# A change to a kernel

A Trainium2 kernel in Tile for eight cores. Each change is traced through the code before it is run; then its result is given, and at the end why.

## The inputs

From the reference program:

~~~python
D_MODEL = 1024
BATCH = 1
SEQ = 512
DEPTH = 1
CTX_LEN = 256
GRID_W = 64
GLA_HEADS = 4
GLA_DK = 128
GLA_DV = 256
GLA_RANK = 16
GLA_TAU = 16.0
GLA_CHUNK = 64
GLA_QK = GLA_HEADS * GLA_DK
GLA_V = GLA_HEADS * GLA_DV
RET_HEADS = 4
RET_DK = 128
RET_DV = 256
RET_CHUNK = 128
RET_QK = RET_HEADS * RET_DK
RET_V = RET_HEADS * RET_DV
ROPE_BASE = 10000.0
N_GROUPS = 4
EXPERTS_PER_GROUP = 8
N_EXPERTS = N_GROUPS * EXPERTS_PER_GROUP
TOP_K = 2
EXPERT_FF = 256
MOE_BLOCK = 128
NORM_EPS = 1e-6
IN_SPLITS = (GLA_QK, GLA_QK, GLA_V, GLA_V, GLA_RANK, GLA_RANK,
             RET_QK, RET_QK, RET_V, RET_V, D_MODEL, D_MODEL)
IN_WIDTH = sum(IN_SPLITS)
kernel_name = 'hybrid_gla_retention_hmoe_dit_block'
_drawn_inputs = setup_float32
def setup_float32(seed: int = 0) -> dict:
    key = jax.random.key(0)
    ks = jax.random.split(key, 24)
    def nrm(k, shape, scale):
        return jax.random.normal(k, shape, jnp.float32) * scale
    D = D_MODEL
    return {
        'x': nrm(ks[0], (BATCH, SEQ, D), 1.0),
        'c': nrm(ks[1], (BATCH, D), 1.0),
        'ctx': nrm(ks[2], (BATCH, CTX_LEN, D), 1.0),
        'c_ctx': nrm(ks[3], (D,), 1.0),
        'w_ada': nrm(ks[4], (DEPTH, D, 6 * D), D ** -0.5),
        'b_ada': nrm(ks[5], (DEPTH, 6 * D), 0.02),
        'norm_mix': 1.0 + nrm(ks[6], (DEPTH, D), 0.05),
        'norm_ffn': 1.0 + nrm(ks[7], (DEPTH, D), 0.05),
        'w_in': nrm(ks[8], (DEPTH, D, IN_WIDTH), D ** -0.5),
        'gla_lr_w': nrm(ks[9], (DEPTH, 2, GLA_RANK, GLA_QK), GLA_RANK ** -0.5),
        'gla_lr_b': nrm(ks[10], (DEPTH, 2, GLA_QK), 0.1),
        'gla_norm': 1.0 + nrm(ks[11], (DEPTH, GLA_DV), 0.05),
        'w_branch_gla': nrm(ks[12], (DEPTH, GLA_V, D), GLA_V ** -0.5),
        'w_branch_ret': nrm(ks[13], (DEPTH, RET_V, D), RET_V ** -0.5),
        'w_out': nrm(ks[14], (DEPTH, D, D), D ** -0.5),
        'w_router_group': nrm(ks[15], (DEPTH, D, N_GROUPS), D ** -0.5),
        'b_router_group': nrm(ks[16], (DEPTH, N_GROUPS), 0.01),
        'w_router_expert': nrm(ks[17], (DEPTH, D, N_EXPERTS), D ** -0.5),
        'b_router_expert': nrm(ks[18], (DEPTH, N_EXPERTS), 0.01),
        'w_expert_gate': nrm(ks[19], (DEPTH, N_EXPERTS, D, EXPERT_FF), D ** -0.5),
        'w_expert_up': nrm(ks[20], (DEPTH, N_EXPERTS, D, EXPERT_FF), D ** -0.5),
        'w_expert_down': nrm(ks[21], (DEPTH, N_EXPERTS, EXPERT_FF, D), EXPERT_FF ** -0.5),
        'norm_final': 1.0 + nrm(ks[22], (D,), 0.05),
    }
def setup_float32(seed=0):
    import zlib
    import numpy as np
    out = dict(_drawn_inputs(seed))
    spreads = {}
    factors = {'b_router_group': 5.789, 'b_router_expert': 2.854, 'gla_lr_b': 2.741}
    for name, (base, spread) in spreads.items():
        noise = np.random.default_rng([zlib.crc32(name.encode()), seed]).standard_normal(out[name].shape)
        drawn = base * np.exp(spread * noise) if base else spread * noise
        out[name] = __import__('jax').numpy.asarray(drawn.astype(out[name].dtype))
    for name, factor in factors.items():
        out[name] = (out[name] * factor).astype(out[name].dtype)
    return out
def setup_inputs():
    return {k: jnp.asarray(v).astype(jnp.bfloat16) for k, v in setup_float32(0).items()}
~~~

## The kernel

This version passes the check below. Parts that the changes do not touch are left out, as marked.

~~~python
import math
from contextlib import ExitStack
import ml_dtypes
import numpy as np
import concourse.bass as bass
from concourse import mybir
BF = mybir.dt.bfloat16
F32 = mybir.dt.float32
U16 = mybir.dt.uint16
F16 = mybir.dt.float16
ACT = mybir.ActivationFunctionType
ALU = mybir.AluOpType
AX = mybir.AxisListType
GROUPS = [list(range(8))]
EPS = 1e-6
def input_shard_spec():
    return {}
def _tables():
    p = np.arange(128)
    f = np.zeros((128, 320), np.float32)
    f[:, 0:128] = np.eye(128)
    same = (p[:, None] // 64 == p[None, :] // 64) & (p[:, None] % 32 == p[None, :] % 32)
    f[:, 128:256] = same / 1024.0
    f[:, 256:320] = (p[:, None] // 64 * 32 + p[:, None] % 32 == p[None, 0:64]) / 1024.0
    b = np.zeros((128, 1412), np.float32)
    b[:, 0:128] = np.eye(128)
    perm = np.zeros((128, 128))
    for m in range(128):
        if m % 64 < 32:
            perm[m + 32, m] = -1.0
        else:
            perm[m - 32, m] = 1.0
    b[:, 128:256] = perm
    b[:, 256:384] = p[:, None] < p[None, :]
    b[:, 384:512] = p[None, :] < p[:, None]
    for m in range(128):
        b[m // 32 % 2, 1156 + m] = 1.0
        b[2 + m // 32 % 2, 1284 + m] = 1.0
    b[0:32, 512:640] = p[0:32, None] == p[None, :] % 32
    for v in range(4):
        for m in range(128):
            o = 4 * v + 2 * (m // 32 % 2)
            b[o:o + 2, 640 + v * 128 + m] = 1.0
    for c in range(4):
        b[4 + 2 * c:6 + 2 * c, 1152 + c] = 1.0
    rope = np.zeros((2, 128, 2, 512), np.float32)
    rope[0, :, 0, :] = 1.0
    t = np.arange(512)
    inv = 10000.0 ** (-np.arange(32, dtype=np.float32) / 32)
    for m in range(128):
        pos = (t // 64) if m < 64 else (t % 64)
        ang = pos.astype(np.float32) * inv[m % 32]
        rope[1, m, 0, :] = np.cos(ang)
        rope[1, m, 1, :] = np.sin(ang)
    core = np.zeros((8, 128, 4), np.float32)
    for r in range(8):
        h = r % 4
        if r < 4:
            core[r, :, 0] = 1.0
        else:
            core[r, :, 1] = 1.0
            for d, base in enumerate((-5.0, -5.5)):
                lg = math.log1p(-(2.0 ** (base - h))) * 16.0
                core[r, :, 2 + d] = lg - math.log(-math.expm1(lg))
    io = np.zeros((128, 516), np.float16)
    io[:, 0:512] = np.arange(1, 513)
    io[:, 512:516] = 1 + 128 * np.arange(4)
    return f, b.astype(ml_dtypes.bfloat16), rope.astype(ml_dtypes.bfloat16), core, io
def kernel(tc, ins, outs):
    nc = tc.nc
    with ExitStack() as es:
        _body(tc, nc, ins, outs, es)
def _body(tc, nc, ins, outs, es):
    V, A, P, T, S = nc.vector, nc.scalar, nc.gpsimd, nc.tensor, nc.sync
    keep = es.enter_context(tc.sbuf_pool(name="keep", bufs=1))
    work = es.enter_context(tc.sbuf_pool(name="wk", bufs=2))
    psum = es.enter_context(tc.psum_pool(name="ps", bufs=1))
    cnt = [0]
    SHARE = {
        "x": "m8a", "wa2": "m8a", "weu1": "m8a",
        "hT": "m8b", "H2": "m8b", "R": "m8b", "wvg": "m8c", "wed0": "m8c",
        "oT0": "m8d", "xg": "m8d", "F": "m8d", "oT1": "m8e", "GG": "m8e",
        "wo0": "m8f", "Y": "m8f", "wo1": "m8g", "part": "m8g",
        "xc": "m4a", "sgate": "m4a", "wa1": "m4b", "wm": "m4b", "th": "m4c", "St": "m4c",
        "w_k": "m2a", "hl": "m2a", "w_q": "m2b", "h2": "m2b", "rope": "m2c", "hf": "m2c", "vl": "m2d", "h2T": "m2d", "dg4": "m2d",
        "AT": "m1a", "h2b": "m1a", "lrl": "m1f", "a2h": "m2a", "of": "m1b", "pkc": "m1b", "dg2": "m1b", "shb": "m2c", "lr512": "m1g", "osrc1": "m1g", "lr256": "m1h", "osrc2": "m1h", "oS1": "m1d", "nr4": "m1d", "dum": "m1c", "ysrc": "m1c",
    }
    WTAG = {"da": ("f512", 5), "dm": ("f512", 5), "xx": ("f512", 5), "r0": ("f512", 5), "ru": ("f512", 5), "a2": ("f512", 5),
            "nj": ("sqj", 2), "sqj": ("sqj", 2), "yg": ("f256", 3), "sil": ("f256", 3), "nb": ("f256", 3)}
    def sb(shape, dt=BF, name=None):
        cnt[0] += 1
        n = name or f"t{cnt[0]}"
        return keep.tile(shape, dt, name=n, tag=SHARE.get(n, n))
    kp = sb
    def wk(shape, dt=BF, tag="w"):
        cnt[0] += 1
        tg, bufs = WTAG.get(tag, (tag, 2))
        return work.tile(shape, dt, name=f"{tag}{cnt[0]}", tag=tg, bufs=bufs)
    def ps(shape, dt=F32, tag="ch"):
        cnt[0] += 1
        return psum.tile(shape, dt, name=f"ps{cnt[0]}", tag=tag, bufs={"ch": 4, "kq": 2, "pj": 2}[tag])
    SYNC = mybir.DependencyInfo(mybir.DependencyClass.Sync, mybir.DependencyReason.DATA)
    ORDER = mybir.DependencyInfo(mybir.DependencyClass.NoSync, mybir.DependencyReason.DATA)
    def after(inst, *deps, kind=SYNC):
        for d in deps:
            tc.add_manual_dep(inst.ins, d.ins.name, kind)
        return inst
    chain = []
    def load(out, in_, *deps, lag=4):
        d = S.dma_start(out=out, in_=in_)
        if len(chain) >= lag:
            after(d, chain[-lag])
        after(d, *deps)
        chain.append(d)
        if pend:
            after(S.dma_start(out=pend[0][0], in_=pend[0][1]), d, kind=ORDER)
            pend.pop(0)
        return d
    pend = []
    A.preload_act_table_set("natural_log_exp_and_others")
# ... lines 121 to 129 left out
    A.dma_start(out=ct[:, 0], in_=ins["c"][0].rearrange("(p k) -> p k", k=8))
    A.dma_start(out=ct[:, 1], in_=ins["c_ctx"][:].rearrange("(p k) -> p k", k=8))
    cb = kp([128, 1412], name="cb")
    A.dma_start(out=cb[:, 0:128], in_=d_b[:, 0:128])
    ident = cb[:, 0:128]
    dum = kp([128, 512], name="dum")
    P.memset(dum[:], 0.0)
    def warm(n, *deps):
        p = ps([128, 512], tag="pj")
        for _ in range(n):
            after(T.matmul(p[:], lhsT=dum[:, 0:128], rhs=dum[:], start=True, stop=True), *deps, kind=ORDER)
# ... lines 141 to 152 left out
    x = sb([128, 4, 1024], name="x")
    def xload(i, n=1):
        return S.dma_start(out=x[:, i:i + n], in_=ins["x"][0, i * 128:(i + n) * 128].rearrange("(t p) d -> p t d", p=128))
    xload(0)
# ... lines 157 to 164 left out
    P.memset(eps[:], EPS)
    def rsqrt_a(out, in_, n, scale=1.0):
        t = wk([128, n], F32, tag=f"rs{n}")
        A.activation(out=t[:], in_=in_, func=ACT.Ln, bias=eps[:], scale=scale)
        return A.activation(out=out, in_=t[:], func=ACT.Exp, scale=-0.5)
    def rsqrt(out, in_, n, scale=None):
        t = wk([128, n], F32, tag=f"rs{n}")
        if scale is None:
            V.tensor_scalar(out=t[:], in0=in_, scalar1=EPS, scalar2=None, op0=ALU.add)
        else:
            V.tensor_scalar(out=t[:], in0=in_, scalar1=scale, scalar2=EPS, op0=ALU.mult, op1=ALU.add)
        P.tensor_tensor(out=out, in0=t[:], in1=mhalf[:, 0:n], op=ALU.pow)
    def exchange(dst, src, pat, kind, sizes=None):
        with tc.collective(replica_groups=GROUPS, shared_outs=[dst], sems=1) as cc:
            (recv,) = cc.sems
            n = cc.remote_dma_broadcast_einops(dst, src, remote_sem=recv, **{kind: pat}, **({"sizes": sizes} if sizes else {}))
            cc.wait_inc(recv, n, acquire=[dst])
    ctf = ct[:].rearrange("p a b -> p (a b)")
    ec = sb([128, 16], F32, name="ec")
    A.activation(out=ec[:], in_=ctf, func=ACT.Exp, scale=-1.0)
    V.tensor_scalar(out=ec[:], in0=ec[:], scalar1=1.0, scalar2=None, op0=ALU.add)
    V.reciprocal(ec[:], ec[:])
    scf = sb([128, 2, 8], F32, name="scf")
    V.tensor_tensor(out=scf[:].rearrange("p a b -> p (a b)"), in0=ec[:], in1=ctf, op=ALU.mult)
    sct = sb([128, 4, 8], name="sct")
    V.tensor_copy(sct[:, 0:2], scf[:])
    V.tensor_tensor(out=sct[:, 2:4], in0=scf[:], in1=sct[:, 0:2], op=ALU.subtract)
# ... lines 192 to 200 left out
    V.tensor_tensor(out=a1[:], in0=pa[:, :, 0:2], in1=bt[:].unsqueeze(2).to_broadcast([128, 2, 2]), op=ALU.add)
# ... lines 202 to 211 left out
    ami = V.scalar_tensor_tensor(out=am[:], in0=g16[:, 8:16, :], scalar=1.0, in1=vt[:, 0:8].unsqueeze(2).to_broadcast([128, 8, 2]), op0=ALU.add, op1=ALU.mult)
    def small(out, in_, *deps):
        return after(S.dma_start(out=out, in_=in_), *(deps or (ami,)))
    chain.append(after(xload(2, 2), a1i))
    def wcols(off, n, dst):
        load(dst, w_in[:, bass.ds(off, n)].rearrange("(k p) c -> p k c", p=128), ami)
    wlr = sb([128, 8, 32], name="wlr")
# ... lines 219 to 234 left out
    def build_h(tiles, cc, hT, eng):
# ... lines 236 to 250 left out
        W = nt * 128
# ... lines 252 to 254 left out
                    ptp = ps([128, 2, W], tag=("kq", "pj", "ch", "ch")[k // 2])
                pt = ptp[:, k % 2]
            else:
                pt = ps([128, W], tag=("kq", "pj", "ch", "ch")[k % 4])[:]
# ... lines 259 to 270 left out
    for j in range(2):
        load(wa2[:, 4 * j:4 * j + 4], w_ada[:, bass.ds(2048 + pid * 512, 512)].rearrange("(p k) c -> p k c", k=8)[:, 4 * j:4 * j + 4])
    def late_small(out, in_):
        pend.append((out, in_))
    ba2 = sb([2, 512], name="ba2")
# ... lines 276 to 290 left out
    nr4 = kp([4, 512], name="nr4")
# ... lines 292 to 295 left out
    io = kp([128, 516], F16, name="io")
# ... lines 297 to 304 left out
    for j in range(4):
        load(wo[j // 2][:, 2 * (j % 2):2 * (j % 2) + 2, :], ins["w_out"][0, j * 256:j * 256 + 256].rearrange("(k p) c -> p k c", p=128))
    def expert_load(nm, dst, e):
        load(dst, ins[nm][0, bass.ds(pid + 8 * e, 1)].rearrange("o (k p) c -> p (o k) c", p=128))
    weg = sb([128, 4, 8, 256], name="weg")
    weu = [sb([128, 2, 8, 256], name="weu0"), None]
    wed = [None, sb([128, 2, 2, 1024], name="wed1")]
# ... lines 312 to 320 left out
    V.tensor_scalar(out=gwm[:], in0=pgw[:], scalar1=isg, scalar2=None, op0=ALU.mult)
    bz = sb([128, 2], F32, name="bz")
    V.scalar_tensor_tensor(out=bz[:], in0=vt[:, 8:10], scalar=isg, in1=core[:, 2:4], op0=ALU.mult, op1=ALU.add)
    gn = sb([128, 2], F32, name="gn")
    V.tensor_scalar(out=gn[:], in0=vt[:, 10:12], scalar1=isg, scalar2=isr, op0=ALU.mult, op1=ALU.add)
    def projT(w, h, W, m=128, dep=None, tag="pj"):
        p = ps([m, W], tag=tag)
        for k in range(8):
            mm = T.matmul(p[:], lhsT=w[:, k, :], rhs=h[:, k, :], start=k == 0, stop=k == 7)
            if dep is not None:
                after(mm, dep, kind=ORDER)
        return p
    Eall = [sb([128, 6, 2], F32), sb([128, 6, 2], F32)]
    last_exp = []
    def low_rank(h, W):
        plr = ps([128, W], tag="pj")
        for k in range(2):
            for g in range(4):
                T.matmul(plr[32 * g:32 * g + 32, :], lhsT=wlr[:, 2 * g + k, :], rhs=h[:, 2 * g + k, :], start=k == 0, stop=k == 1)
        lr = sb([128, W], name=f"lr{W}")
        A.copy(lr[:], plr[:])
        return lr
    def decays(lr, W, need_q, at, d):
        n = W // 128
        out = []
# ... lines 346 to 375 left out
    lrl = low_rank(hT, 512)
    lrc = low_rank(hTc, 256)
    dl, dc = [], []
    for d in range(2):
        dl.append(decays(lrl, 512, True, (2, 0), d))
        dc.append(decays(lrc, 256, False, (0, 4), d))
    def ktrans(kk, n, eng):
        p = ps([128, n, 128], BF)
        for i in range(n):
            T.transpose(p[:, i], kk[:, i * 128:i * 128 + 128], ident)
        t = sb([128, n, 128])
        if eng == 0:
            A.copy(t[:], p[:])
        else:
            V.tensor_copy(t[:], p[:])
        return t
    def rope_apply(w, scale):
        p = projT(w, hT, 512, tag="kq")
        t = wk([128, 512], BF, tag="rt")
        A.activation(out=t[:], in_=p[:], func=ACT.Copy)
        r0 = wk([128, 512], F32, tag="r0")
        V.scalar_tensor_tensor(out=r0[:], in0=p[:], scalar=scale, in1=rope[:, 0], op0=ALU.mult, op1=ALU.mult)
        pp = ps([128, 512])
        T.matmul(pp[:], lhsT=cb[:, 128:256], rhs=t[:], start=True, stop=True)
        u = wk([128, 512], F32, tag="ru")
        V.scalar_tensor_tensor(out=u[:], in0=pp[:], scalar=scale, in1=rope[:, 1], op0=ALU.mult, op1=ALU.mult)
        r = sb([128, 512], F32)
        P.tensor_tensor(out=r[:], in0=r0[:], in1=u[:], op=ALU.add)
        return r
    kr = rope_apply(wk_, 1.0)
    qr = rope_apply(wq, 128.0 ** -0.5)
    pa2 = ps([2, 512])
    for k in range(8):
        T.matmul(pa2[:], lhsT=sct[:, 0:3:2, k], rhs=wa2[:, k, :], start=k == 0, stop=False)
    T.matmul(pa2[:], lhsT=cb[0:2, 0:2], rhs=ba2[:], start=False, stop=True)
    a2h = wk([2, 1024], tag="sqj")
    A.copy(a2h[:, 0:512], pa2[:])
    V.tensor_tensor(out=a2h[:, 512:1024], in0=pa2[:], in1=a2h[:, 0:512], op=ALU.subtract)
    a2g = sb([16, 1024], name="a2g")
    exchange(a2g[:], a2h[:], "R p f -> S (R p) f", "repeat")
    weu[1] = sb([128, 2, 8, 256], name="weu1")
    for e in range(2):
        expert_load("w_expert_up", weu[1][:, e], e + 2)
    pk_ = projT(wk_, hTc, 256)
    pk = sb([128, 256], F32, name="pkc")
    A.copy(pk[:], pk_[:])
    kc = []
    for d in range(2):
        t = sb([128, 256])
        V.tensor_tensor(out=t[:], in0=pk[:], in1=dc[d]["ek"][:], op=ALU.mult)
        kc.append(t)
    vc = sb([128, 2, 256], name="vc")
    pvc = ps([128, 2, 256], tag="pj")
    for t in range(2):
        for k in range(8):
            T.matmul(pvc[:, t], lhsT=hTc[:, k, t * 128:t * 128 + 128], rhs=wvg[:, k, 0:256], start=k == 0, stop=k == 7)
    A.copy(vc[:], pvc[:])
    kcT = [ktrans(kc[d], 2, 0) for d in range(2)]
    kk, qq = [], []
    for d in range(2):
        t = sb([128, 512])
        V.tensor_tensor(out=t[:], in0=kr[:], in1=dl[d]["ek"][:], op=ALU.mult)
        kk.append(t)
    for d in range(2):
        t = sb([128, 512])
        P.tensor_tensor(out=t[:], in0=qr[:], in1=dl[d]["eq"][:], op=ALU.mult)
        qq.append(t)
    klT = [ktrans(kk[d], 4, 0) for d in range(2)]
    vl = sb([128, 4, 256], name="vl")
    sgate = sb([128, 4, 256], F32, name="sgate")
    for t in range(2):
        p = ps([128, 2, 256], tag="pj")
        for b in range(2):
            for k in range(8):
                T.matmul(p[:, b], lhsT=hT[:, k, (2 * t + b) * 128:(2 * t + b) * 128 + 128], rhs=wvg[:, k, 0:256], start=k == 0, stop=k == 7)
        A.copy(vl[:, 2 * t:2 * t + 2], p[:])
    Dst = []
    for d in range(2):
        dd = sb([128, 5], F32)
        ef = Eall[d][:].rearrange("p n c -> p (n c)")
        V.tensor_tensor(out=dd[:], in0=ef[:, 1:10:2], in1=ef[:, 2:12:2], op=ALU.mult)
        Dst.append(dd)
    Sin = [{}, {}]
    prev = [None, None]
    for n in range(5):
        for d in range(2):
            pos_ = n if d == 0 else 5 - n
            if d == 0:
                kT, vv, i = (kcT[0], vc, pos_) if pos_ < 2 else (klT[0], vl, pos_ - 2)
                dcol = n
            else:
                kT, vv, i = (kcT[1], vc, pos_ - 4) if pos_ >= 4 else (klT[1], vl, pos_)
                dcol = pos_ - 1
            p = ps([128, 256])
            T.matmul(p[:], lhsT=kT[:, i], rhs=vv[:, i], start=True, stop=prev[d] is None)
            if prev[d] is not None:
                T.matmul(p[:], lhsT=ident, rhs=prev[d][:], start=False, stop=True)
            s = sb([128, 256])
            if d == 0:
                A.activation(out=s[:], in_=p[:], func=ACT.Copy, scale=Dst[d][:, dcol:dcol + 1])
            else:
                V.tensor_scalar(out=s[:], in0=p[:], scalar1=Dst[d][:, dcol:dcol + 1], scalar2=None, op0=ALU.mult)
            prev[d] = s
            if n >= 1:
                Sin[d][n - 1 if d == 0 else 4 - n] = s
    pA = []
    for d in range(2):
        p = ps([128, 4, 128])
        for i in range(4):
            sl = slice(i * 128, i * 128 + 128)
            lastA = T.matmul(p[:, i], lhsT=kk[d][:, sl], rhs=qq[d][:, sl], start=True, stop=True)
        pA.append(p)
    AT = sb([128, 4, 128], name="AT")
    A.copy(AT[:], pA[0][:])
    V.copy_predicated(AT[:], cb[:, 384:512].bitcast(U16).unsqueeze(1).to_broadcast([128, 4, 128]), pA[1][:])
    last_gate = []
    pre18 = after(A.preload_act_table(ACT.Silu), *last_exp, kind=ORDER)
    for t in range(2):
        p = ps([128, 2, 256], tag="pj")
        for b in range(2):
            for k in range(8):
                T.matmul(p[:, b], lhsT=hT[:, k, (2 * t + b) * 128:(2 * t + b) * 128 + 128], rhs=wvg[:, k, 256:512], start=k == 0, stop=k == 7)
        last_gate.append(after(A.activation(out=sgate[:, 2 * t:2 * t + 2], in_=p[:], func=ACT.Silu), pre18, kind=ORDER))
    wed[0] = sb([128, 2, 2, 1024], name="wed0")
    for e in range(2):
        expert_load("w_expert_down", wed[0][:, e], e)
    oTt = [sb([128, 2, 8, 256], name=f"oT{i}") for i in range(2)]
    oT = [oTt[i // 2][:, i % 2] for i in range(4)]
    ysrc = kp([128, 512], name="ysrc")
    osrc = [None] * 4
    order = (1, 2, 0, 3)
# ... lines 507 to 514 left out
        T.matmul(p, lhsT=AT[:, i], rhs=vl[:, i], start=True, stop=False)
        T.matmul(p, lhsT=qq[0][:, sl], rhs=Sin[0][i][:], start=False, stop=False)
        last_po = T.matmul(p, lhsT=qq[1][:, sl], rhs=Sin[1][i][:], start=False, stop=True)
        bs = wk([128, 6], F32, tag="st")
        V.bn_stats(out=bs[:], in_=p)
        V.bn_aggr(out=mv[:, i], in_=bs[:])
    e2 = sb([128, 4], F32, name="e2")
    V.scalar_tensor_tensor(out=e2[:], in0=mv[:, :, 0], scalar=isg, in1=mv[:, :, 0], op0=ALU.mult, op1=ALU.mult)
    V.scalar_tensor_tensor(out=e2[:], in0=e2[:], scalar=EPS, in1=mv[:, :, 1], op0=ALU.add, op1=ALU.add)
    mu = sb([128, 4], F32, name="mu")
    V.tensor_scalar(out=mu[:], in0=mv[:, :, 0], scalar1=isr, scalar2=-1.0, op0=ALU.mult, op1=ALU.mult)
    rso = sb([128, 4], F32, name="rso")
    P.tensor_tensor(out=rso[:], in0=e2[:], in1=mhalf[:], op=ALU.pow)
    nmu = sb([128, 4], F32, name="nmu")
    V.tensor_tensor(out=nmu[:], in0=mu[:], in1=rso[:], op=ALU.mult)
# ... lines 530 to 535 left out
        on = wk([128, 256], BF, tag="on")
        V.tensor_tensor(out=on[:], in0=nb[:], in1=sgate[:, i], op=ALU.mult)
# ... lines 538 to 541 left out
        last_o.append(A.activation(out=o[:, 0], in_=pt[:, 0], func=ACT.Copy, scale=gn[:, 0:1]))
        V.tensor_scalar(out=o[:, 1], in0=pt[:, 1], scalar1=gn[:, 1:2], scalar2=None, op0=ALU.mult)
# ... lines 544 to 547 left out
        last_gate.append(after(A.activation(out=th[:, b], in_=p[:], func=ACT.Tanh, scale=0.5), pre18, kind=ORDER))
    pre6 = after(A.preload_act_table_set("natural_log_exp_and_others"), *last_gate, *last_o, kind=ORDER)
    with tc.collective(replica_groups=GROUPS, shared_outs=[oT[i] for i in range(4)], sems=4) as cc:
        sems = list(cc.sems)
        ns = []
        for n, i in enumerate(order):
            ns.append(cc.remote_dma_broadcast_einops(oT[i], osrc[i][:].rearrange("p b t -> p (b t)"), remote_sem=sems[n], repeat="R p f -> S p R f"))
        for n, i in enumerate(order):
            cc.wait_inc(sems[n], ns[n], acquire=[oT[i]])
    for i in order:
        p = ps([128, 2, 128])
        ov = oT[i].rearrange("p r (b t) -> p (r b) t", t=128)
        for br_i in range(2):
            for k in range(8):
                T.matmul(p[:, br_i], lhsT=wb[:, br_i * 8 + k, :], rhs=ov[:, br_i * 8 + k, :], start=k == 0, stop=k == 7)
        yg = wk([128, 2, 128], F32, tag="yg")
        V.scalar_tensor_tensor(out=yg[:], in0=th[:, :, i * 128:i * 128 + 128], scalar=1.0, in1=p[:], op0=ALU.add, op1=ALU.mult)
        V.tensor_tensor(out=ysrc[:, i * 128:i * 128 + 128], in0=yg[:, 0], in1=yg[:, 1], op=ALU.add)
    yT = kp([128, 8, 64], name="yT")
    exchange(yT[:], ysrc[:].rearrange("p (s t) -> p s t", t=64), "R p S f -> S p R f", "rearrange")
    nf2 = kp([128, 2, 512], name="nf2")
    for v in range(2):
        p = ps([128, 512])
        T.matmul(p[:], lhsT=cb[0:4, 1156 + v * 128:1284 + v * 128], rhs=nr4[:], start=True, stop=True)
        A.copy(nf2[:, v], p[:])
    bc = kp([128, 4, 512], F32, name="bc")
    for v in range(4):
        p = ps([128, 512])
        sel = cb[0:16, 640 + v * 128:768 + v * 128]
        T.matmul(p[:], lhsT=sel, rhs=a2g[:, 0:512], start=True, stop=False)
        T.matmul(p[:], lhsT=sel, rhs=a2g[:, 512:1024], start=False, stop=True)
        if v == 2:
            V.scalar_tensor_tensor(out=bc[:, v], in0=p[:], scalar=1.0, in1=nf2[:, 0], op0=ALU.add, op1=ALU.mult)
        else:
            A.activation(out=bc[:, v], in_=p[:], func=ACT.Copy, scale=0.5 if v == 0 else 1.0)
    wrf = kp([128, 8, 36], F32, name="wrf")
    V.tensor_copy(wrf[:], wr[:])
    brf = kp([1, 36], F32, name="brf")
    V.tensor_copy(brf[:], br[:])
    onef = kp([1, 64], F32, name="onef")
    P.memset(onef[:], 1.0)
    ones = kp([128, 128], name="ones")
    P.memset(ones[:], 1.0)
    pn = ps([128, 8], BF)
    T.transpose(pn[:], nfr[:], ident[0:8, 0:8])
    nfc = sb([128, 8], F32, name="nfc")
    V.tensor_copy(nfc[:], pn[:])
    pc = ps([128, 4, 4])
    for i in range(4):
        for v in range(2):
            T.matmul(pc[:, i], lhsT=a2g[:, v * 512 + i * 128:v * 512 + i * 128 + 128], rhs=cb[0:16, 1152:1156], start=v == 0, stop=v == 1)
    cc4 = sb([128, 2, 2, 4], F32, name="cc4")
    V.tensor_copy(cc4[:], pc[:].rearrange("p i (v h) -> p v h i", v=2))
    A2c = sb([128, 8], F32, name="A2c")
    V.scalar_tensor_tensor(out=A2c[:], in0=cc4[:, 1].rearrange("p h i -> p (h i)"), scalar=1.0, in1=nfc[:], op0=ALU.add, op1=ALU.mult)
    wrm = kp([128, 8, 36], F32, name="wrm")
    V.tensor_tensor(out=wrm[:], in0=wrf[:], in1=A2c[:].unsqueeze(2).to_broadcast([128, 8, 36]), op=ALU.mult)
    shb = sb([128, 8, 64], F32, name="shb")
    V.tensor_copy(shb[:], cc4[:, 0].rearrange("p h i -> p (h i)").unsqueeze(2).to_broadcast([128, 8, 64]))
    pcs = ps([64, 36])
    for k in range(8):
        T.matmul(pcs[:], lhsT=shb[:, k], rhs=wrf[:, k], start=k == 0, stop=False)
    T.matmul(pcs[:], lhsT=onef[:], rhs=brf[:], start=False, stop=True)
    cst = kp([64, 36], F32, name="cst")
    V.tensor_copy(cst[:], pcs[:])
    ph = ps([128, 512])
# ... lines 614 to 619 left out
    V.tensor_tensor(out=hl[:], in0=ph[:], in1=bc[:, 0], op=ALU.mult)
    V.tensor_tensor(out=hl[:], in0=hl[:], in1=xo[:], op=ALU.add)
    jk = wk([128, 512], BF, tag="nj")
    s1 = wk([128, 1], F32, tag="ns")
    A.activation(out=jk[:], in_=hl[:], func=ACT.Square, accum_out=s1[:])
    pf = ps([128, 2])
    T.matmul(pf[:, 0:1], lhsT=fold, rhs=s1[:], start=True, stop=True)
# ... lines 627 to 631 left out
    A.activation(out=rt_[:], in_=pf[0:64, 1:2], func=ACT.Ln, bias=eps[0:64])
    A.activation(out=r2t[:], in_=rt_[:], func=ACT.Exp, scale=-0.5)
    h2 = sb([128, 512], F32, name="h2")
    V.scalar_tensor_tensor(out=h2[:], in0=hl[:], scalar=r2[:], in1=bc[:, 2], op0=ALU.mult, op1=ALU.mult)
    h2b = sb([128, 512], name="h2b")
    V.tensor_tensor(out=h2b[:], in0=h2[:], in1=bc[:, 1], op=ALU.add)
    H2 = sb([128, 8, 512], name="H2")
# ... lines 639 to 650 left out
    lg = sb([64, 36], F32, name="lg")
    V.scalar_tensor_tensor(out=lg[:], in0=pl[:], scalar=r2t[:], in1=cst[:], op0=ALU.mult, op1=ALU.add)
    nm = sb([64, 8], F32, name="nm")
    V.tensor_reduce(out=nm[:, 0:1], in_=lg[:, 0:4], axis=AX.X, op=ALU.max)
    oh = sb([64, 4], F32, name="oh")
    V.tensor_scalar(out=oh[:], in0=lg[:, 0:4], scalar1=nm[:, 0:1], scalar2=None, op0=ALU.is_ge)
    gd = sb([64, 4], F32, name="gd")
    V.tensor_scalar(out=gd[:], in0=lg[:, 0:4], scalar1=nm[:, 0:1], scalar2=None, op0=ALU.subtract)
    eg = sb([64, 4], F32, name="eg")
    x1 = A.activation(out=eg[:], in_=gd[:], func=ACT.Exp, accum_out=nm[:, 2:3])
    se = sb([64, 4, 8], F32, name="se")
    V.tensor_tensor(out=se[:], in0=lg[:, 4:36].rearrange("p (g e) -> p g e", g=4), in1=oh[:].unsqueeze(2).to_broadcast([64, 4, 8]), op=ALU.mult)
    sel = sb([64, 8], F32, name="sel")
    V.tensor_reduce(out=sel[:], in_=se[:].rearrange("p g e -> p e g"), axis=AX.X, op=ALU.add)
    top = sb([64, 8], F32, name="top")
    V.max(out=top[:], in_=sel[:])
    ed = sb([64, 8], F32, name="ed")
    V.tensor_scalar(out=ed[:], in0=sel[:], scalar1=top[:, 0:1], scalar2=None, op0=ALU.subtract)
    ex = sb([64, 8], F32, name="ex")
    x2 = A.activation(out=ex[:], in_=ed[:], func=ACT.Exp)
    m2 = sb([64, 8], F32, name="m2")
    V.scalar_tensor_tensor(out=m2[:], in0=sel[:], scalar=top[:, 1:2], in1=ex[:], op0=ALU.is_ge, op1=ALU.mult, accum_out=nm[:, 4:5])
    V.tensor_tensor(out=nm[:, 5:6], in0=nm[:, 4:5], in1=nm[:, 2:3], op=ALU.mult)
    V.reciprocal(nm[:, 6:7], nm[:, 5:6])
    V.tensor_scalar(out=m2[:], in0=m2[:], scalar1=nm[:, 6:7], scalar2=None, op0=ALU.mult)
    wt = sb([64, 8, 4], name="wt")
    V.tensor_tensor(out=wt[:], in0=m2[:].unsqueeze(2).to_broadcast([64, 8, 4]), in1=oh[:].unsqueeze(1).to_broadcast([64, 8, 4]), op=ALU.mult)
    after(A.preload_act_table(ACT.Silu), x1, x2, kind=ORDER)
    WT = sb([128, 4, 4], name="WT")
    exchange(WT[:], wt[:], "R (j p) S e -> S (R p) j e", "rearrange", {"p": 16})
    M = sb([128, 4, 4], name="M")
    V.tensor_scalar(out=M[:], in0=WT[:], scalar1=0.0, scalar2=None, op0=ALU.is_gt)
    C = sb([128, 4, 4], name="C")
    P.memset(C[:, 0], 0.0)
    for j in range(3):
        V.tensor_tensor(out=C[:, j + 1], in0=C[:, j], in1=M[:, j], op=ALU.add)
    pp = ps([128, 16])
    T.matmul(pp[:], lhsT=cb[:, 256:384], rhs=M[:].rearrange("p j e -> p (j e)"), start=True, stop=False)
    T.matmul(pp[:], lhsT=ones[:], rhs=C[:].rearrange("p j e -> p (j e)"), start=False, stop=True)
    M1 = sb([128, 4, 4], F32, name="M1")
    V.tensor_tensor(out=M1[:], in0=pp[:].rearrange("p (j e) -> p j e", e=4), in1=io[:, 512:516].unsqueeze(1).to_broadcast([128, 4, 4]), op=ALU.add)
    V.tensor_tensor(out=M1[:], in0=M1[:], in1=M[:], op=ALU.mult)
    slot = sb([128, 4], F32, name="slot")
    V.tensor_reduce(out=slot[:], in_=M1[:], axis=AX.X, op=ALU.add)
    wtok = sb([128, 4], F32, name="wtok")
    GG = sb([128, 2, 4, 512], name="GG")
    G, Gw = GG[:, 0], GG[:, 1]
    for j in range(4):
        V.tensor_scalar(out=G[:, j], in0=io[:, 0:512], scalar1=slot[:, j:j + 1], scalar2=None, op0=ALU.is_equal)
    V.tensor_reduce(out=wtok[:], in_=WT[:], axis=AX.X, op=ALU.add)
    for j in range(4):
        V.tensor_scalar(out=Gw[:, j], in0=io[:, 0:512], scalar1=slot[:, j:j + 1], scalar2=wtok[:, j:j + 1], op0=ALU.is_equal, op1=ALU.mult)
    xg = sb([128, 8, 512], name="xg")
    pgu = [ps([128, 4, 128]) for _ in range(4)]
    def gu(k):
        for e in range(4):
            for w_i, w in enumerate((weg[:, e], weu[e // 2][:, e % 2])):
                for b in range(2):
                    T.matmul(pgu[e][:, w_i * 2 + b], lhsT=w[:, k, b * 128:b * 128 + 128], rhs=xg[:, k, e * 128:e * 128 + 128], start=k + w_i + b == 0, stop=k == 7 and w_i + b == 2)
    for i in range(8):
        p = ps([128, 512], tag=("pj", "kq")[i % 2])
        for j in range(4):
            T.matmul(p[:], lhsT=H2[:, j // 2 * 4 + i // 4 * 2 + j % 2, (i % 4) * 128:(i % 4) * 128 + 128], rhs=G[:, j], start=j == 0, stop=j == 3)
        if i % 2 == 0:
            V.tensor_copy(xg[:, i], p[:])
        else:
            A.copy(xg[:, i], p[:])
        if i > 0:
            gu(i - 1)
    gu(7)
    St = sb([128, 4, 512], name="St")
    hid = []
    for e in range(4):
        s = wk([128, 2, 128], F32, tag="sil")
        A.activation(out=s[:], in_=pgu[e][:, 0:2], func=ACT.Silu)
        t = sb([128, 2, 128])
        V.tensor_tensor(out=t[:], in0=s[:], in1=pgu[e][:, 2:4], op=ALU.mult)
        hid.append(t)
    for e in range(4):
        p = ps([128, 4, 128], BF)
        for j in range(4):
            T.transpose(p[:, j], Gw[:, j, e * 128:e * 128 + 128], ident)
        V.tensor_copy(St[:, e], p[:].rearrange("p a b -> p (a b)"))
    Y = sb([128, 4, 1024], name="Y")
    for e in range(4):
        for h in range(2):
            py = ps([128, 512], tag=("pj", "kq")[h])
            for b in range(2):
                T.matmul(py[:], lhsT=hid[e][:, b], rhs=wed[e // 2][:, e % 2, b, h * 512:h * 512 + 512], start=b == 0, stop=b == 1)
            if h == 0:
                A.copy(Y[:, e, 0:512], py[:])
            else:
                V.tensor_copy(Y[:, e, 512:1024], py[:])
    part = sb([128, 8, 512], name="part")
    R = sb([128, 8, 512], name="R")
    F = sb([128, 8, 512], name="F")
    hf = sb([128, 512], F32, name="hf")
    of = sb([128, 512], name="of")
    out_v = outs[0][0].rearrange("(r a l) (h f) -> a h l r f", a=2, l=32, h=2)
    for a in range(2):
        for j in range(2):
            for h in range(2):
                p = ps([128, 512], tag=("ch", "kq")[h])
                for e in range(4):
                    T.matmul(p[:], lhsT=St[:, e, (2 * a + j) * 128:(2 * a + j) * 128 + 128], rhs=Y[:, e, h * 512:h * 512 + 512], start=e == 0, stop=e == 3)
                if h == 0:
                    V.tensor_copy(part[:, 4 * a + 2 * h + j], p[:])
                else:
                    A.copy(part[:, 4 * a + 2 * h + j], p[:])
        exchange(R[64 * a:64 * a + 64], part[:, 4 * a:4 * a + 4], "R (S p) q f -> S (q p) R f", "rearrange", {"p": 16})
    for a in range(2):
        rows = slice(64 * a, 64 * a + 64)
        pr = ps([128, 512], tag="pj")
        for r in range(8):
            T.matmul(pr[rows, :], lhsT=ident[rows, rows], rhs=R[rows, r], start=r == 0, stop=r == 7)
        V.tensor_tensor(out=hf[rows, :], in0=pr[rows, :], in1=bc[rows, 3], op=ALU.mult)
        V.tensor_tensor(out=hf[rows, :], in0=hf[rows, :], in1=hl[rows, :], op=ALU.add)
        jk = wk([128, 512], BF, tag="nj")
        s1 = wk([128, 1], F32, tag="ns")
        A.activation(out=jk[rows, :], in_=hf[rows, :], func=ACT.Square, accum_out=s1[rows, :])
        pf = ps([128, 1], tag="pj")
        T.matmul(pf[rows, :], lhsT=fold[rows, rows], rhs=s1[rows, :], start=True, stop=True)
        t = wk([128, 1], F32, tag="fe")
        V.tensor_scalar(out=t[rows, :], in0=pf[rows, :], scalar1=EPS, scalar2=None, op0=ALU.add)
        r3 = wk([128, 1], F32, tag="r3")
        P.tensor_tensor(out=r3[rows, :], in0=t[rows, :], in1=mhalf[rows, 0:1], op=ALU.pow)
        V.scalar_tensor_tensor(out=of[rows, :], in0=hf[rows, :], scalar=r3[rows, :], in1=nf2[rows, 1], op0=ALU.mult, op1=ALU.mult)
        exchange(F[rows], of[rows, :], "R p f -> S p R f", "repeat")
        for h in range(2):
            S.dma_start(out=out_v[a, h], in_=F[64 * a + 32 * h:64 * a + 32 * h + 32])
~~~

## The check

Each version is built for the chip and then run in the instruction-level simulator with its race detector on. The run must end, and the outputs must be finite and agree with the reference within bounds. A version can fail by a data race, a semaphore race, a deadlock, NaN or inf, wrong values, a read of memory that it has not written, or a refusal by the build. The simulator fills memory that was never written with NaN and refuses most reads of bytes that still belong to an earlier tile. Tile gives a tile its slot at its first write; tiles of one tag take their slots in the order in which the code first writes them, while other ready work may be reordered; a deadlock over slots is found when the kernel is built. The race detector takes semaphore waits and drains, with what follows from them, as order. Queue order serves between TensorE's matmuls and transposes, except in the row-tile case below; on another engine it does not order a compute instruction's write after an earlier compute instruction's read, whatever the distance. It also counts as data races, when nothing orders them, two engines on one PSUM bank and 32-partition quadrant, reads included; two matmuls from different row tiles of one tiling mode into one bank and quadrant; and two Pool instructions in which different Q7 cores both read or both write the same 16 partitions, the cores being counted from each operand's start partition. A wait on an engine's compute instruction covers its earlier compute instructions. Most reads of SBUF or PSUM bytes last written under another tensor's name are refused, padding included.

## Change 1, to the kernel above

~~~diff
--- before.py
+++ after.py
@@ -7,12 +7,15 @@
 BF = mybir.dt.bfloat16
 F32 = mybir.dt.float32
 U16 = mybir.dt.uint16
+I32 = mybir.dt.int32
 F16 = mybir.dt.float16
 ACT = mybir.ActivationFunctionType
 ALU = mybir.AluOpType
 AX = mybir.AxisListType
 GROUPS = [list(range(8))]
 EPS = 1e-6
+WN = 128
+PK = 256
 def input_shard_spec():
     return {}
 def _tables():
@@ -64,7 +67,7 @@
                 core[r, :, 2 + d] = lg - math.log(-math.expm1(lg))
     io = np.zeros((128, 516), np.float16)
     io[:, 0:512] = np.arange(1, 513)
-    io[:, 512:516] = 1 + 128 * np.arange(4)
+    io[:, 512:516] = 1 + WN * np.arange(4)
     return f, b.astype(ml_dtypes.bfloat16), rope.astype(ml_dtypes.bfloat16), core, io
 def kernel(tc, ins, outs):
     nc = tc.nc
@@ -79,11 +82,11 @@
     SHARE = {
         "x": "m8a", "wa2": "m8a", "weu1": "m8a",
         "hT": "m8b", "H2": "m8b", "R": "m8b", "wvg": "m8c", "wed0": "m8c",
-        "oT0": "m8d", "xg": "m8d", "F": "m8d", "oT1": "m8e", "GG": "m8e",
+        "oT0": "m8d", "xg": "m8d", "F": "m8d", "oT1": "m8e", "Gw": "m8e", "H2T": "m8d",
         "wo0": "m8f", "Y": "m8f", "wo1": "m8g", "part": "m8g",
         "xc": "m4a", "sgate": "m4a", "wa1": "m4b", "wm": "m4b", "th": "m4c", "St": "m4c",
         "w_k": "m2a", "hl": "m2a", "w_q": "m2b", "h2": "m2b", "rope": "m2c", "hf": "m2c", "vl": "m2d", "h2T": "m2d", "dg4": "m2d",
-        "AT": "m1a", "h2b": "m1a", "lrl": "m1f", "a2h": "m2a", "of": "m1b", "pkc": "m1b", "dg2": "m1b", "shb": "m2c", "lr512": "m1g", "osrc1": "m1g", "lr256": "m1h", "osrc2": "m1h", "oS1": "m1d", "nr4": "m1d", "dum": "m1c", "ysrc": "m1c",
+        "AT": "m1a", "h2b": "m1a", "lrl": "m1f", "a2h": "m2a", "of": "m1b", "pkc": "m1b", "dg2": "m1b", "shb": "m2c", "G": "m2d", "hid0": "kc0", "hid1": "kc1", "hid2": "first0", "Y3": "m2c", "St3": "m1f", "G3": "m1a", "lr512": "m1g", "osrc1": "m1g", "lr256": "m1h", "osrc2": "m1h", "oS1": "m1d", "nr4": "m1d", "dum": "m1c", "ysrc": "m1c",
     }
     WTAG = {"da": ("f512", 5), "dm": ("f512", 5), "xx": ("f512", 5), "r0": ("f512", 5), "ru": ("f512", 5), "a2": ("f512", 5),
             "nj": ("sqj", 2), "sqj": ("sqj", 2), "yg": ("f256", 3), "sil": ("f256", 3), "nb": ("f256", 3)}
@@ -421,7 +424,7 @@
     A.copy(pk[:], pk_[:])
     kc = []
     for d in range(2):
-        t = sb([128, 256])
+        t = sb([128, 256], name=f"kc{d}")
         V.tensor_tensor(out=t[:], in0=pk[:], in1=dc[d]["ek"][:], op=ALU.mult)
         kc.append(t)
     vc = sb([128, 2, 256], name="vc")
@@ -470,7 +473,7 @@
             T.matmul(p[:], lhsT=kT[:, i], rhs=vv[:, i], start=True, stop=prev[d] is None)
             if prev[d] is not None:
                 T.matmul(p[:], lhsT=ident, rhs=prev[d][:], start=False, stop=True)
-            s = sb([128, 256])
+            s = sb([128, 256], name="first0" if n == 0 and d == 0 else None)
             if d == 0:
                 A.activation(out=s[:], in_=p[:], func=ACT.Copy, scale=Dst[d][:, dcol:dcol + 1])
             else:
@@ -586,6 +589,8 @@
     V.tensor_copy(brf[:], br[:])
     onef = kp([1, 64], F32, name="onef")
     P.memset(onef[:], 1.0)
+    z16 = kp([128, 16], name="z16")
+    P.memset(z16[:], 0.0)
     ones = kp([128, 128], name="ones")
     P.memset(ones[:], 1.0)
     pn = ps([128, 8], BF)
@@ -678,70 +683,153 @@
     after(A.preload_act_table(ACT.Silu), x1, x2, kind=ORDER)
     WT = sb([128, 4, 4], name="WT")
     exchange(WT[:], wt[:], "R (j p) S e -> S (R p) j e", "rearrange", {"p": 16})
-    M = sb([128, 4, 4], name="M")
-    V.tensor_scalar(out=M[:], in0=WT[:], scalar1=0.0, scalar2=None, op0=ALU.is_gt)
-    C = sb([128, 4, 4], name="C")
-    P.memset(C[:, 0], 0.0)
-    for j in range(3):
-        V.tensor_tensor(out=C[:, j + 1], in0=C[:, j], in1=M[:, j], op=ALU.add)
-    pp = ps([128, 16])
-    T.matmul(pp[:], lhsT=cb[:, 256:384], rhs=M[:].rearrange("p j e -> p (j e)"), start=True, stop=False)
-    T.matmul(pp[:], lhsT=ones[:], rhs=C[:].rearrange("p j e -> p (j e)"), start=False, stop=True)
-    M1 = sb([128, 4, 4], F32, name="M1")
-    V.tensor_tensor(out=M1[:], in0=pp[:].rearrange("p (j e) -> p j e", e=4), in1=io[:, 512:516].unsqueeze(1).to_broadcast([128, 4, 4]), op=ALU.add)
-    V.tensor_tensor(out=M1[:], in0=M1[:], in1=M[:], op=ALU.mult)
+    MT = sb([128, 4, 4], name="MT")
+    wej = WT[:].rearrange("p j e -> p e j")
+    V.tensor_scalar(out=MT[:], in0=wej, scalar1=0.0, scalar2=None, op0=ALU.is_gt)
+    C = sb([128, 17], name="C")
+    V.tensor_tensor_scan(out=C[:, 1:17], data0=MT[:].rearrange("p e j -> p (e j)"), data1=z16[:], initial=0.0, op0=ALU.add, op1=ALU.add)
+    pq = ps([128, 21])
+    T.matmul(pq[:, 0:16], lhsT=cb[:, 256:384], rhs=MT[:].rearrange("p e j -> p (e j)"), start=True, stop=False)
+    T.matmul(pq[:, 0:16], lhsT=ones[:], rhs=C[:, 0:16], start=False, stop=True)
+    T.matmul(pq[:, 16:21], lhsT=ones[:], rhs=C[:, 0:17:4], start=True, stop=True)
+    pos = pq[:, 0:16].rearrange("p (e j) -> p e j", j=4)
+    S1 = sb([128, 4, 4], F32, name="S1")
+    V.scalar_tensor_tensor(out=S1[:], in0=pos, scalar=1.0, in1=MT[:], op0=ALU.add, op1=ALU.mult)
     slot = sb([128, 4], F32, name="slot")
-    V.tensor_reduce(out=slot[:], in_=M1[:], axis=AX.X, op=ALU.add)
+    V.tensor_reduce(out=slot[:], in_=S1[:].rearrange("p e j -> p j e"), axis=AX.X, op=ALU.add)
+    G = sb([128, 4, PK], name="G")
+    for j in range(4):
+        V.tensor_scalar(out=G[:, j], in0=io[:, 0:PK], scalar1=slot[:, j:j + 1], scalar2=None, op0=ALU.is_equal)
+    offi = sb([1, 8], I32, name="offi")
+    V.tensor_scalar(out=offi[:, 0:5], in0=pq[0:1, 16:21], scalar1=float(PK), scalar2=None, op0=ALU.min)
+    reg = [0] + [T.value_load(offi[0:1, e:e + 1], min_val=0, max_val=PK) for e in range(1, 4)]
+    off = sb([128, 5], F32, name="off")
+    V.tensor_copy(off[:], pq[:, 16:21])
+    cnt_ = sb([128, 5], F32, name="cnt")
+    V.tensor_tensor(out=cnt_[:, 0:4], in0=off[:, 1:5], in1=off[:, 0:4], op=ALU.subtract)
+    ov = sb([1, 8], F32, name="ov")
+    V.tensor_scalar(out=ov[:, 0:4], in0=cnt_[0:1, 0:4], scalar1=float(WN), scalar2=None, op0=ALU.is_gt)
+    V.tensor_reduce(out=ov[:, 4:5], in_=ov[:, 0:4], axis=AX.X, op=ALU.max)
+    V.tensor_scalar(out=ov[:, 5:6], in0=off[0:1, 4:5], scalar1=float(PK), scalar2=2.0, op0=ALU.is_gt, op1=ALU.mult)
+    V.tensor_tensor(out=ov[:, 4:5], in0=ov[:, 4:5], in1=ov[:, 5:6], op=ALU.max)
+    ovi = sb([1, 8], I32, name="ovi")
+    V.tensor_copy(ovi[:, 0:5], ov[:, 0:5])
+    dpos = sb([128, 4, 4], F32, name="dpos")
+    V.tensor_tensor(out=dpos[:], in0=pos, in1=off[:, 0:4].unsqueeze(2).to_broadcast([128, 4, 4]), op=ALU.subtract)
+    cov = sb([128, 4, 4], F32, name="cov")
+    V.scalar_tensor_tensor(out=cov[:], in0=dpos[:], scalar=float(WN), in1=MT[:], op0=ALU.is_lt, op1=ALU.mult)
+    V.scalar_tensor_tensor(out=cov[:], in0=pos, scalar=float(PK), in1=cov[:], op0=ALU.is_lt, op1=ALU.mult)
+    S2 = sb([128, 4, 4], F32, name="S2")
+    V.tensor_tensor(out=S2[:], in0=dpos[:], in1=io[:, 512:516].unsqueeze(2).to_broadcast([128, 4, 4]), op=ALU.add)
+    V.tensor_tensor(out=S2[:], in0=S2[:], in1=cov[:], op=ALU.mult)
+    row = sb([128, 4], F32, name="row")
+    V.tensor_reduce(out=row[:], in_=S2[:].rearrange("p e j -> p j e"), axis=AX.X, op=ALU.add)
     wtok = sb([128, 4], F32, name="wtok")
-    GG = sb([128, 2, 4, 512], name="GG")
-    G, Gw = GG[:, 0], GG[:, 1]
+    V.tensor_reduce(out=wtok[:], in_=WT[:], axis=AX.X, op=ALU.add)
+    Gw = sb([128, 4, 4 * WN], name="Gw")
     for j in range(4):
-        V.tensor_scalar(out=G[:, j], in0=io[:, 0:512], scalar1=slot[:, j:j + 1], scalar2=None, op0=ALU.is_equal)
-    V.tensor_reduce(out=wtok[:], in_=WT[:], axis=AX.X, op=ALU.add)
-    for j in range(4):
-        V.tensor_scalar(out=Gw[:, j], in0=io[:, 0:512], scalar1=slot[:, j:j + 1], scalar2=wtok[:, j:j + 1], op0=ALU.is_equal, op1=ALU.mult)
-    xg = sb([128, 8, 512], name="xg")
-    pgu = [ps([128, 4, 128]) for _ in range(4)]
+        V.tensor_scalar(out=Gw[:, j], in0=io[:, 0:4 * WN], scalar1=row[:, j:j + 1], scalar2=wtok[:, j:j + 1], op0=ALU.is_equal, op1=ALU.mult)
+    xg = sb([128, 8, PK + WN], name="xg")
+    P.memset(xg[:, :, PK:], 0.0)
+    part = sb([128, 8, 512], name="part")
+    P.memset(part[:], 0.0)
+    pgu = [ps([128, 4, WN]) for _ in range(4)]
+    def gate_up(p, e, k, win):
+        for w_i, w in enumerate((weg[:, e], weu[e // 2][:, e % 2])):
+            for b in range(2):
+                T.matmul(p[:, w_i * 2 + b], lhsT=w[:, k, b * 128:b * 128 + 128], rhs=win, start=k + w_i + b == 0, stop=k == 7 and w_i + b == 2)
     def gu(k):
         for e in range(4):
-            for w_i, w in enumerate((weg[:, e], weu[e // 2][:, e % 2])):
-                for b in range(2):
-                    T.matmul(pgu[e][:, w_i * 2 + b], lhsT=w[:, k, b * 128:b * 128 + 128], rhs=xg[:, k, e * 128:e * 128 + 128], start=k + w_i + b == 0, stop=k == 7 and w_i + b == 2)
+            gate_up(pgu[e], e, k, xg[:, k, bass.ds(reg[e], WN)])
     for i in range(8):
-        p = ps([128, 512], tag=("pj", "kq")[i % 2])
+        p = ps([128, PK], tag=("pj", "kq")[i % 2])
         for j in range(4):
             T.matmul(p[:], lhsT=H2[:, j // 2 * 4 + i // 4 * 2 + j % 2, (i % 4) * 128:(i % 4) * 128 + 128], rhs=G[:, j], start=j == 0, stop=j == 3)
         if i % 2 == 0:
-            V.tensor_copy(xg[:, i], p[:])
+            V.tensor_copy(xg[:, i, 0:PK], p[:])
         else:
-            A.copy(xg[:, i], p[:])
+            A.copy(xg[:, i, 0:PK], p[:])
         if i > 0:
             gu(i - 1)
     gu(7)
     St = sb([128, 4, 512], name="St")
-    hid = []
-    for e in range(4):
-        s = wk([128, 2, 128], F32, tag="sil")
-        A.activation(out=s[:], in_=pgu[e][:, 0:2], func=ACT.Silu)
-        t = sb([128, 2, 128])
-        V.tensor_tensor(out=t[:], in0=s[:], in1=pgu[e][:, 2:4], op=ALU.mult)
-        hid.append(t)
-    for e in range(4):
+    cnt_h = [3, 2, 1, 0]
+    def hidden(p, width, rare=False):
+        s = wk([128, 2, width], F32, tag="sil")
+        A.activation(out=s[:], in_=p[:, 0:2], func=ACT.Silu)
+        t = wk([128, 2, width], BF, tag="on") if rare else sb([128, 2, width], name=f"hid{cnt_h.pop()}")
+        V.tensor_tensor(out=t[:], in0=s[:], in1=p[:, 2:4], op=ALU.mult)
+        return t
+    def down(out, h, e, mm=WN):
+        for c in range(2):
+            py = ps([128, 512], tag=("pj", "kq")[c])
+            for b in range(2):
+                T.matmul(py[0:mm], lhsT=h[:, b], rhs=wed[e // 2][:, e % 2, b, c * 512:c * 512 + 512], start=b == 0, stop=b == 1)
+            if c == 0:
+                A.copy(out[0:mm, 0:512], py[0:mm])
+            else:
+                V.tensor_copy(out[0:mm, 512:1024], py[0:mm])
+    def weights_by_slot(out, w):
         p = ps([128, 4, 128], BF)
         for j in range(4):
-            T.transpose(p[:, j], Gw[:, j, e * 128:e * 128 + 128], ident)
-        V.tensor_copy(St[:, e], p[:].rearrange("p a b -> p (a b)"))
+            T.transpose(p[0:WN, j], w[:, j], ident)
+        V.tensor_copy(out, p[0:WN].rearrange("p a b -> p (a b)"))
+    hid = [hidden(pgu[e], WN) for e in range(4)]
+    for e in range(4):
+        weights_by_slot(St[0:WN, e], Gw[:, :, e * WN:e * WN + WN])
     Y = sb([128, 4, 1024], name="Y")
     for e in range(4):
-        for h in range(2):
-            py = ps([128, 512], tag=("pj", "kq")[h])
-            for b in range(2):
-                T.matmul(py[:], lhsT=hid[e][:, b], rhs=wed[e // 2][:, e % 2, b, h * 512:h * 512 + 512], start=b == 0, stop=b == 1)
-            if h == 0:
-                A.copy(Y[:, e, 0:512], py[:])
-            else:
-                V.tensor_copy(Y[:, e, 512:1024], py[:])
-    part = sb([128, 8, 512], name="part")
+        down(Y[:, e], hid[e], e)
+    ENG = [mybir.EngineType.PE, mybir.EngineType.Activation, mybir.EngineType.DVE, mybir.EngineType.Pool, mybir.EngineType.SP]
+    over = nc.values_load(ovi[0:1, 4:5], min_val=0, max_val=2)
+    with tc.If(over == 1):
+        S3 = sb([128, 4, 4], F32, name="S3")
+        V.tensor_tensor(out=S3[:], in0=MT[:], in1=cov[:], op=ALU.subtract)
+        V.scalar_tensor_tensor(out=S3[:], in0=dpos[:], scalar=float(1 - WN), in1=S3[:], op0=ALU.add, op1=ALU.mult)
+        G3 = sb([128, 4, WN], name="G3")
+        St3 = sb([128, 512], name="St3")
+        Y3 = sb([128, 1024], name="Y3")
+        for e in range(4):
+            long = nc.values_load(ovi[0:1, e:e + 1], min_val=0, max_val=1)
+            with tc.If(long != 0):
+                start = T.value_load(offi[0:1, e:e + 1], min_val=0, max_val=PK - WN)
+                p3 = ps([128, 4, WN])
+                for k in range(8):
+                    gate_up(p3, e, k, xg[:, k, bass.ds(start + WN, WN)])
+                h3 = hidden(p3, WN, True)
+                for j in range(4):
+                    V.tensor_scalar(out=G3[:, j], in0=io[:, 0:WN], scalar1=S3[:, e, j:j + 1], scalar2=wtok[:, j:j + 1], op0=ALU.is_equal, op1=ALU.mult)
+                weights_by_slot(St3[0:WN], G3)
+                down(Y3, h3, e)
+                for a in range(2):
+                    for j in range(2):
+                        for h in range(2):
+                            p = ps([128, 512], tag=("ch", "kq")[h])
+                            t = 2 * a + j
+                            T.matmul(p[:], lhsT=St3[0:WN, t * 128:t * 128 + 128], rhs=Y3[0:WN, h * 512:h * 512 + 512], start=True, stop=True)
+                            V.tensor_tensor(out=part[:, 4 * a + 2 * h + j], in0=p[:], in1=part[:, 4 * a + 2 * h + j], op=ALU.add)
+    with tc.If(over == 2):
+        wd = sb([128, 4, 4], F32, name="wd")
+        V.tensor_tensor(out=wd[:], in0=MT[:], in1=cov[:], op=ALU.subtract)
+        V.tensor_tensor(out=wd[:], in0=wd[:], in1=wej, op=ALU.mult)
+        H2T = sb([128, 8, 512], name="H2T")
+        for i in range(8):
+            p = ps([128, 4, 128], BF)
+            for j in range(4):
+                T.transpose(p[:, j], H2[:, j // 2 * 4 + i // 4 * 2 + j % 2, (i % 4) * 128:(i % 4) * 128 + 128], ident)
+            V.tensor_copy(H2T[:, i], p[:].rearrange("p a b -> p (a b)"))
+        for e in range(4):
+            for t in range(4):
+                p3 = ps([128, 4, 128])
+                for k in range(8):
+                    gate_up(p3, e, k, H2T[:, k, t * 128:t * 128 + 128])
+                h3 = hidden(p3, 128, True)
+                for h in range(2):
+                    p = ps([128, 512], tag=("pj", "kq")[h])
+                    for b in range(2):
+                        T.matmul(p[:], lhsT=h3[:, b], rhs=wed[e // 2][:, e % 2, b, h * 512:h * 512 + 512], start=b == 0, stop=b == 1)
+                    q = t // 2 * 4 + 2 * h + t % 2
+                    V.scalar_tensor_tensor(out=part[:, q], in0=p[:], scalar=wd[:, e, t:t + 1], in1=part[:, q], op0=ALU.mult, op1=ALU.add)
     R = sb([128, 8, 512], name="R")
     F = sb([128, 8, 512], name="F")
     hf = sb([128, 512], F32, name="hf")
@@ -752,11 +840,9 @@
             for h in range(2):
                 p = ps([128, 512], tag=("ch", "kq")[h])
                 for e in range(4):
-                    T.matmul(p[:], lhsT=St[:, e, (2 * a + j) * 128:(2 * a + j) * 128 + 128], rhs=Y[:, e, h * 512:h * 512 + 512], start=e == 0, stop=e == 3)
-                if h == 0:
-                    V.tensor_copy(part[:, 4 * a + 2 * h + j], p[:])
-                else:
-                    A.copy(part[:, 4 * a + 2 * h + j], p[:])
+                    T.matmul(p[:], lhsT=St[0:WN, e, (2 * a + j) * 128:(2 * a + j) * 128 + 128], rhs=Y[0:WN, e, h * 512:h * 512 + 512], start=e == 0, stop=e == 3)
+                q = 4 * a + 2 * h + j
+                V.tensor_tensor(out=part[:, q], in0=p[:], in1=part[:, q], op=ALU.add)
         exchange(R[64 * a:64 * a + 64], part[:, 4 * a:4 * a + 4], "R (S p) q f -> S (q p) R f", "rearrange", {"p": 16})
     for a in range(2):
         rows = slice(64 * a, 64 * a + 64)
~~~

### Trace

1. The hunks, in order.
 - Constants `I32`, `WN = 128`, `PK = 256`. `io` columns 512:516 keep their values.
 - `SHARE`: `Gw` on m8e, `H2T` on m8d, `G` on m2d, `hid0..2` on kc0, kc1 and first0, `Y3` on m2c, `St3` on m1f, `G3` on m1a.
 - The `kc` tiles and the first state get names.
 - `z16` [128,16] is added, zeroed on Pool.
 - Routing: `M`, `C`, `M1` become `MT`, `C` [128,17], a scan, `pq` [128,21], `S1`, `G`, `offi`, registers, `off`, `cnt_`, `ov`, `ovi`, `dpos`, `cov`, `S2`, `row`, `Gw`.
 - `xg` becomes [128,8,384] with a zeroed tail. `part` is zeroed early.
 - Expert helpers, two `tc.If` blocks, and an accumulating combine into `part`.

2. Constants and tags. `1 + WN * arange(4)` gives 1, 129, 257, 385, the old values. Sizes per partition: `G` is 4·256·2 = 2048 B; `Gw` is 4·512·2 = 4096 B, half of the old `GG`; `xg` is 8·384·2 = 6144 B, below the old 8192; `H2T` is 8192, the old size of `xg`; `Y3` is 2048, like `shb` (8·64·4); `G3` and `St3` are 1024 each. Only small new names (`z16`, `S1`, `S2`, `dpos` and the like) add space.

3. First-write order on shared tags. On m8d the code writes `oT0`, then `xg`, then `H2T` inside the second `If`, then `F`. Is `xg` read after `H2T` takes the slot? Its last read is `xg[:, k, bass.ds(start + WN, WN)]` in the first `If`, which the code places earlier. On m2c: `rope`, `shb`, `Y3`, `hf`; the reads of `shb` end at `pcs`. On m2d `G` follows `h2T`; `h2T`'s reads lie in partly left out lines, but `lg` consumes their result before `WT`. No reversed order appears.

4. `hid` names. `cnt_h = [3, 2, 1, 0]` pops 0, 1, 2, 3, so `hid0` uses the `kc0` slot, `hid1` `kc1`, `hid2` `first0`, `hid3` its own. `kc[d]` is last read by `ktrans`. The first state is read at n = 1 through `prev[0]` and is not stored in `Sin`, because `if n >= 1` skips n = 0. All three predecessors are dead by then.

5. The routing block. The removed code held `P.memset(C[:, 0], 0.0)`, which initialised the first prefix column before the adds. Question: does the new code still initialise column 0 of the new `C`? The lines are `C = sb([128, 17], name="C")` and `V.tensor_tensor_scan(out=C[:, 1:17], data0=MT..., data1=z16[:], initial=0.0, ...)`. The output has 16 elements, columns 1 to 16.
 - First element: C[:,1] = 0 + MT[e=0,j=0] + 0.
 - Middle: C[:,8] is the sum of the first eight entries.
 - Last: C[:,16] is the total of all sixteen.
 `initial=0.0` seeds the running state; it is not an element of the output pattern. The Trainium skill's account of scalar operands and write accounting has the engine write exactly as many elements as the destination pattern names, so the seed does not become a seventeenth write.

6. Readers of column 0. `T.matmul(pq[:, 0:16], lhsT=ones[:], rhs=C[:, 0:16], ...)` takes columns 0 to 15. `rhs=C[:, 0:17:4]` takes columns 0, 4, 8, 12, 16. Both contain column 0. Could something else have written it? `P.memset(z16[:], 0.0)` fills a different tile, and `P.memset(ones[:], 1.0)` another. The name `C` is not in `SHARE`, so `sb` gives it a tag of its own with one buffer, and no earlier tile with that tag exists. No printed line between the `C` tile and the first matmul writes `C[:, 0]`. The left out regions all precede or lie outside this block, and `C` is created here. The column's 2 bytes on all 128 partitions are therefore read without a writer.

7. Consequence. The memory holds NaN by the simulator's fill. Column 0 of the product with `ones` sums that column over 128 partitions, so `pq[:, 0]` and `pq[:, 16]` would be NaN. Those feed `S1`, `slot`, `offi`, `off`, `dpos` and everything below. The semaphore wait on the scan supplies columns 1:17 but no order can supply a write that is absent. The read lies on the unconditional path.

8. PSUM groups in `pq`. Columns 0:16 open with `start=True`, accumulate once and finish; columns 16:21 then use `start=True` in the same bank. The Trainium skill says such a start clears bits over the bank, not data; nothing accumulates into 0:16 afterwards. That part is sound.

9. Registers and windows. `offi` clamps offsets to 256; `xg` has 384 columns, so a window at 256 ends at 384 exactly. In the rare branch a long expert has more than 128 rows with a total of at most 256, so its offset is below 128 and `max_val=PK - WN` holds; `start + WN` plus 128 also stays within 384. With intended values these bounds close. `offi[:, 0:5]` and `ovi[:, 0:5]` cover the columns loaded.

10. `part` and the combine. `P.memset(part[:], 0.0)` writes SBUF on Pool, legal there. The combine reads PSUM `p` and SBUF `part` on VectorE, one PSUM input, within the skill's limit. Every `part[:, q]` is written before the add. The `xg` tail is zeroed on Pool, columns 256:384, while the copies write 0:256; together they cover every window.

11. Conditional helpers. In the rare path `hidden` uses tag "on", [128,2,128] bf16 = 512 B, the size of the other `on` tiles. `Y3`, `St3` and `G3` are filled whole before their matmuls.

12. Weighing. Steps 2 to 4 and 8 to 11 found no competing fault. Step 6 gives a certain fault on every schedule, met at the first matmul over `C[:, 0:16]`: an unwritten column is read. It would show as NaN if the read itself were let through, so the neighbouring class is NaN. The forecast is a read of memory that was never written.

Verdict before the run: it reads memory that it has not written, or goes out of bounds (chance of passing: 4 in 100).

### Result

The version read memory that it had not written, or went out of bounds.

~~~text
concourse.bass_interp.WorkerFailure: Worker process crashed during simulation: 1 (exit code 1), 2 (exit code 1), 3 (exit code 1), 4 (exit code 1), 5 (exit code 1), 6 (exit code 1), 7 (exit code 1), 8 (exit code 1)
Worker 1 raised RuntimeError: Attempt to read data for sbuf tensor C_1200 (id: 215) accessed memory that's partially uninitialized
(The other workers' errors are in this exception's `raised`, and on stderr.)
~~~

## Trying a fix

Step 6 found this fault: column 0 of `C`, the tile that the message calls C_1200 (id 215), has no writer before the matmuls over `C[:, 0:16]` and `C[:, 0:17:4]`. The repair supplies the zero that the removed `P.memset(C[:, 0], 0.0)` gave, for that column alone.

~~~diff
--- before.py
+++ after.py
@@ -688,4 +688,5 @@
     V.tensor_scalar(out=MT[:], in0=wej, scalar1=0.0, scalar2=None, op0=ALU.is_gt)
     C = sb([128, 17], name="C")
+    P.memset(C[:, 0:1], 0.0)
     V.tensor_tensor_scan(out=C[:, 1:17], data0=MT[:].rearrange("p e j -> p (e j)"), data1=z16[:], initial=0.0, op0=ALU.add, op1=ALU.add)
     pq = ps([128, 21])
~~~

The memset fills column 0 and the scan fills columns 1 to 16, so all 17 elements have a writer, and the zero makes the prefix sums exclusive. The two writes share no byte, and Tile makes the matmuls wait for both. No space is added. The remaining risk is a fault that the crash hid further on, in the register windows, the two conditional blocks or the reused slots; the printed lines show none. Chance of passing: 82 in 100.

The patched version passed the check.

The pass confirms that the missing zero in column 0 was the only fault the check saw; the patched version was not run on a chip. The patch cures the fault: the prefix sum needs that zero as a value, and the memset writes it. It gives up nothing of the change; the scan and its columns 1 to 16 stay. The printed lines show no second place to mend.

## Why change 1 failed

The deciding rule, that a matmul may not read bytes never written, comes from the check. Before the change `P.memset(C[:, 0], 0.0)` protected these lines. The message does not name the instruction; the matmul over `C[:, 0:16]` is the likely one, since the one over `C[:, 0:17:4]` follows it on the same queue.

On a chip the column would hold leftover bytes, and the product with `ones` would put their sum over 128 partitions into `pq` columns 0 and 16, so the routing would normally be wrong (not run).

The trace in hindsight. The forecast was right, and by the real cause. Step 5 decided it by counting the scan's 16 outputs, and step 6 by finding no other writer of column 0. Recounted: `C[:, 0:17:4]` is columns 0, 4, 8, 12, 16; a window at 256 ends at 384. One sentence of step 2 is unsupported: in `SHARE` only `lrl` and `St3` name m1f, and the printed `low_rank` calls its tiles `lr512` and `lr256`, so on the printed lines `St3` may add 1024 B of its own. The failing run settles the unwritten column. What steps 3, 9 and 11 say of reads and values in the conditional arms is untested by it, since it stopped earlier; the pass of the patched version does not show which arms were entered. In step 3 the order of `h2T` before `G` rested on partly left-out lines, as the step said.

To carry over. When a scan replaces an explicit prefix sum, count the columns its output names and check that the leading zero column still has a writer before any read that includes it.
